# A change to a kernel

A Trainium2 kernel in Tile. Each change is traced through the code before it is run; then its result is given, and at the end why.

## The inputs

From the reference program:

~~~python
D_MODEL = 1024
BATCH = 1
SEQ = 2048
DEPTH = 2
N_A_LAYERS = DEPTH // 2
N_B_LAYERS = DEPTH - N_A_LAYERS
LRU_WIDTH = D_MODEL * 3 // 2
LRU_BLOCKS = 16
LRU_BLOCK_W = LRU_WIDTH // LRU_BLOCKS
CONV_WIDTH = 4
LRU_C = 8.0
N_Q_HEADS = 16
N_KV_HEADS = 2
GROUP = N_Q_HEADS // N_KV_HEADS
HEAD_DIM = 64
ATT_WIDTH = N_Q_HEADS * HEAD_DIM
WINDOW = 128
BLOCK = 128
EPS = 1e-6
kernel_name = "yoco_rglru_swa_sink_alibi_trunk"
_drawn_inputs = setup_inputs
def setup_inputs(seed: int = 0) -> dict:
    key = jax.random.key(seed)
    ks = jax.random.split(key, 20)
    nA, nB, R, D = N_A_LAYERS, N_B_LAYERS, LRU_WIDTH, D_MODEL
    f32 = jnp.float32
    nrm = lambda k, shape, s: jax.random.normal(k, shape, f32) * s
    x = jax.random.normal(ks[0], (BATCH, SEQ, D), f32)
    a_norm_g = 1.0 + nrm(ks[1], (nA, D), 0.02)
    a_w_in = nrm(ks[2], (nA, D, 2 * R), D ** -0.5)
    a_conv_w = nrm(ks[3], (nA, CONV_WIDTH, R), CONV_WIDTH ** -0.5)
    a_conv_b = nrm(ks[4], (nA, R), 0.01)
    a_gate_r_w = nrm(ks[5], (nA, LRU_BLOCKS, LRU_BLOCK_W, LRU_BLOCK_W), LRU_BLOCK_W ** -0.5)
    a_gate_r_b = nrm(ks[6], (nA, R), 0.01)
    a_gate_i_w = nrm(ks[7], (nA, LRU_BLOCKS, LRU_BLOCK_W, LRU_BLOCK_W), LRU_BLOCK_W ** -0.5)
    a_gate_i_b = nrm(ks[8], (nA, R), 0.01)
    a8 = jax.random.uniform(ks[9], (nA, R), f32, 0.9, 0.999)
    a0 = a8 ** (1.0 / LRU_C)
    a_lambda = jnp.log(a0) - jnp.log1p(-a0)
    a_w_out = nrm(ks[10], (nA, R, D), R ** -0.5)
    kv_norm_g = 1.0 + nrm(ks[11], (D,), 0.02)
    w_kv = nrm(ks[12], (D, 2 * N_KV_HEADS * HEAD_DIM), D ** -0.5)
    k_norm_g = 1.0 + nrm(ks[13], (HEAD_DIM,), 0.02)
    b_norm_g = 1.0 + nrm(ks[14], (nB, D), 0.02)
    b_w_in = nrm(ks[15], (nB, D, 2 * ATT_WIDTH), D ** -0.5)
    q_norm_g = 1.0 + nrm(ks[16], (nB, HEAD_DIM), 0.02)
    sinks = nrm(ks[17], (nB, N_Q_HEADS), 0.5)
    b_w_out = nrm(ks[18], (nB, ATT_WIDTH, D), ATT_WIDTH ** -0.5)
    return {"x": x, "a_norm_g": a_norm_g, "a_w_in": a_w_in, "a_conv_w": a_conv_w,
            "a_conv_b": a_conv_b, "a_gate_r_w": a_gate_r_w, "a_gate_r_b": a_gate_r_b,
            "a_gate_i_w": a_gate_i_w, "a_gate_i_b": a_gate_i_b, "a_lambda": a_lambda,
            "a_w_out": a_w_out, "kv_norm_g": kv_norm_g, "w_kv": w_kv, "k_norm_g": k_norm_g,
            "b_norm_g": b_norm_g, "b_w_in": b_w_in, "q_norm_g": q_norm_g, "sinks": sinks,
            "b_w_out": b_w_out}
def setup_inputs(seed=0):
    import zlib
    import numpy as np
    out = dict(_drawn_inputs(seed))
    spreads = {}
    factors = {'a_norm_g': 5.232,
     'a_gate_r_b': 8.0,
     'a_gate_i_b': 8.0,
     'kv_norm_g': 8.0,
     'k_norm_g': 8.0,
     'b_norm_g': 8.0,
     'q_norm_g': 8.0,
     'sinks': 64.0}
    for name, (base, spread) in spreads.items():
        noise = np.random.default_rng([zlib.crc32(name.encode()), seed]).standard_normal(out[name].shape)
        drawn = base * np.exp(spread * noise) if base else spread * noise
        out[name] = __import__('jax').numpy.asarray(drawn.astype(out[name].dtype))
    for name, factor in factors.items():
        out[name] = (out[name] * factor).astype(out[name].dtype)
    return out
~~~

## The kernel

This version passes the check below.

~~~python
import itertools
import math
from contextlib import ExitStack
import numpy as np
import concourse.bass as bass
import concourse.tile as tile
from concourse import mybir
from concourse.masks import make_identity
from concourse._compat import with_exitstack
F32 = mybir.dt.float32
F16 = mybir.dt.float16
BF16 = mybir.dt.bfloat16
I32 = mybir.dt.int32
U32 = mybir.dt.uint32
AF = mybir.ActivationFunctionType
ALU = mybir.AluOpType
AX = mybir.AxisListType
P = 128
S = 2048
D = 1024
R = 1536
NB = S // P
KD = D // P
KR = R // P
CH = 512
NCH = S // CH
NTRI = 4
HEADS = 16
HD = 64
EPS = 1e-6
GCOLS = 576
NEG = -3.0e38
GAP_QK, GAP_SOFT, GAP_PT, NORM_AT, SPLIT_AT = 700.0, 8000.0, 9500.0, 0, 5
RATE = (3, 2, 2, 2)
LN2_15 = 15.0 * math.log(2.0)
DEBUG = ()
@with_exitstack
def trunk(ctx, tc, x, wA, gw, par, gains, woA, wkv, wB, woB, vec, alib, out, dbg=None):
    nc = tc.nc
    dbg = dbg or {}
    act, dve, pool, pe = nc.scalar, nc.vector, nc.gpsimd, nc.tensor
    cp = ctx.enter_context(tc.tile_pool(name="cp", bufs=1))
    wp = ctx.enter_context(tc.tile_pool(name="wp", bufs=1))
    xpool = ExitStack()
    xp = xpool.enter_context(tc.tile_pool(name="xn", bufs=1))
    tmp = [xp]
    dr = ctx.enter_context(tc.tile_pool(name="dr", bufs=1, space=bass.MemoryType.DRAM))
    psA = ExitStack()
    tpb = [2]
    psum = [psA.enter_context(tc.tile_pool(name="psA", bufs=1, space=bass.MemoryType.PSUM))]
    id16 = xp.tile([P, P], F16, name="id16")
    make_identity(nc, id16)
    id32 = xp.tile([P, P], F32, name="id32")
    make_identity(nc, id32)
    ones = cp.tile([P, P], F32, name="ones")
    dve.memset(ones, 1.0)
    mhalf = cp.tile([P, HEADS], F32, name="mhalf")
    dve.memset(mhalf, -0.5)
    gain = xp.tile([P, 3 * KD], F32, name="gain")
    nc.sync.dma_start(gain, gains)
    gabs = xp.tile([P, 3 * KD], F32, name="gabs")
    dve.scalar_tensor_tensor(gabs, gain, -1.0, gain, ALU.mult, ALU.max)
    pr = xp.tile([P, KR, 8], F32, name="pr")
    nc.sync.dma_start(pr, par.rearrange("p (t c) -> p t c", c=8))
    yD = dr.tile([NB, P, KR, P], F32, name="yD")
    x1D = dr.tile([NB, P, D], F32, name="x1D")
    def pst(shape, dt, tag, name, bufs):
        return psum[0].tile(shape, dt, tag=tag, name=name, bufs=bufs)
    cnt = [0]
    def uniq(s):
        cnt[0] += 1
        return f"{s}_{cnt[0]}"
    def floor2(mx, n, keep):
        tp = pst([n, P], F32, "tp", uniq("f2t"), 2)
        pe.transpose(tp, mx, id32)
        m1 = xp.tile([n, 1], F32, tag="f2m", name=uniq("f2m"), bufs=2)
        dve.tensor_reduce(m1, tp, AX.X, ALU.max)
        m2 = xp.tile([n, 1], F32, tag="f2n", name=uniq("f2n"), bufs=2)
        dve.tensor_scalar(m2, m1, 1e-30, None, ALU.max)
        m3 = xp.tile([n, 1], F32, tag="f2o", name=uniq("f2o"), bufs=2)
        dve.tensor_scalar(m3.bitcast(U32), m2.bitcast(U32), 0x7F800000, None, ALU.bitwise_and)
        dg = xp.tile([n, n], F32, tag="f2d", name=uniq("f2d"), bufs=2)
        dve.tensor_scalar(dg, id32[:n, :n], m3, None, ALU.mult)
        bp = pst([P, n], F32, "tp", uniq("f2b"), 2)
        pe.matmul(bp, ones[:n, :], dg, start=True, stop=True)
        dve.tensor_copy(keep, bp)
    def col(name, n=1):
        return tmp[0].tile([P, n], F32, tag=f"{name}{n}", name=uniq(name), bufs=2)
    def mm(o, lhsT, rhs, start, stop):
        pe.matmul(o, lhsT, rhs, start=start, stop=stop, skip_group_check=True)
    cb2 = xp.tile([P, 2], F32, name="cb2")
    cneg = xp.tile([P, KR], F32, name="cneg")
    chalf = xp.tile([P, KR], F32, name="chalf")
    def conv_bounds():
        cabs = xp.tile([P, KR, 5], F32, name="cabs")
        dve.scalar_tensor_tensor(cabs, pr[:, :, 0:5], -1.0, pr[:, :, 0:5], ALU.mult, ALU.max)
        csum = xp.tile([P, KR], F32, name="csum")
        dve.tensor_reduce(csum, cabs[:, :, 0:4], AX.X, ALU.add)
        cmx = xp.tile([P, 2], F32, name="cmx")
        dve.tensor_reduce(cmx[:, 0:1], csum, AX.X, ALU.max)
        dve.tensor_reduce(cmx[:, 1:2], cabs[:, :, 4], AX.X, ALU.max)
        floor2(cmx, 2, cb2)
    def decay():
        nlam = xp.tile([P, KR], F32, name="nlam")
        lamv = pr[:, :, 7]
        dve.tensor_scalar(nlam, lamv, -1.0, None, ALU.mult)
        nal = xp.tile([P, KR], F32, name="nal")
        dve.tensor_tensor(nal, nlam, lamv, ALU.min)
        ee = xp.tile([P, KR], F32, name="ee")
        act.activation(ee, nal, AF.Exp)
        e2 = xp.tile([P, KR], F32, name="e2")
        dve.tensor_scalar(e2, ee, 2.0, None, ALU.add)
        e3 = xp.tile([P, KR], F32, name="e3")
        dve.reciprocal(e3, e2)
        sv = xp.tile([P, KR], F32, name="sv")
        dve.tensor_tensor(sv, ee, e3, ALU.mult)
        s2 = xp.tile([P, KR], F32, name="s2")
        dve.tensor_tensor(s2, sv, sv, ALU.mult)
        hn = xp.tile([P, KR], F32, name="hn")
        dve.tensor_scalar(hn, s2, 1.0 / 17.0, 1.0 / 15.0, ALU.mult, ALU.add)
        for d in (13, 11, 9, 7, 5, 3, 1):
            dve.tensor_tensor(hn, hn, s2, ALU.mult)
            dve.tensor_scalar(hn, hn, 1.0 / d, None, ALU.add)
        dve.tensor_tensor(hn, hn, sv, ALU.mult)
        sp = xp.tile([P, KR], F32, name="sp")
        dve.tensor_scalar(sp, nlam, 0.0, None, ALU.max)
        dve.scalar_tensor_tensor(sp, hn, 2.0, sp, ALU.mult, ALU.add)
        dve.tensor_scalar(cneg, sp, -8.0, None, ALU.mult)
        dve.tensor_scalar(chalf, sp, 4.0, None, ALU.mult)
    def wtile(name):
        return wp.tile([P, 2, 3072], F16, tag="W", name=name, bufs=4)
    def absmax_rows(src, nk, gcol, dest):
        a = col("amx", nk)
        dve.tensor_reduce(a, src, AX.X, ALU.max, apply_absolute_value=True)
        dve.tensor_tensor(a, a, gabs[:, gcol : gcol + nk], ALU.mult)
        dve.tensor_reduce(dest, a, AX.X, ALU.max)
    def row_scales(nk, gcol, inv):
        gs = col("gs", nk)
        dve.tensor_scalar(gs, gain[:, gcol : gcol + nk], inv, 16384.0, ALU.mult, ALU.mult)
        return gs
    def split_flat(src, scale, hi, lo):
        act.activation(hi, src, AF.Copy, scale=scale)
        dve.scalar_tensor_tensor(lo, src, scale, hi, ALU.mult, ALU.subtract)
    def rstd10(ss):
        var = col("var")
        dve.tensor_scalar(var, ss, 1.0 / D, EPS, ALU.mult, ALU.add)
        rs = col("rs")
        pool.tensor_tensor(rs, var, mhalf[:, 0:1], ALU.pow)
        r10 = col("r10")
        dve.tensor_scalar(r10, rs, 1024.0, None, ALU.mult)
        return r10
    def normalize(xb, hi, lo):
        ss = col("ss")
        act.activation(lo.bitcast(BF16), xb, AF.Square, accum_out=ss)
        split_flat(xb, rstd10(ss), hi, lo)
    def transpose_to(parts, dest):
        for w in range(2):
            tp = pst([P, KD, P], F16, "tp", uniq("xt"), tpb[0])
            for k in range(KD):
                pe.transpose(tp[:, k], parts[w][:, k * P : (k + 1) * P], id16)
            if w == 0:
                act.copy(dest[:, w], tp)
            else:
                dve.tensor_copy(dest[:, w], tp)
    def flip(src, dest):
        nc.sync.dma_start_transpose(dest, src)
    def run_side(side, n):
        for _ in range(n):
            if next(side, None) is None:
                return
    def drain(g):
        for _ in g or ():
            pass
    PASSES = ((0, 0), (0, 1), (1, 0))
    p1pool = ExitStack()
    p1 = p1pool.enter_context(tc.tile_pool(name="p1", bufs=1, side="right"))
    ymx = xp.tile([P, NCH, KR], F32, name="ymx")
    xnT = [xp.tile([P, 2 * KD * CH], F16, name=f"xnT{c}") for c in range(NCH)]
    xnV = [t.rearrange("p (w k n) -> p w k n", w=2, k=KD) for t in xnT]
    uhist = xp.tile([P, KR, 3], F32, name="uhist")
    hlast = xp.tile([P, KR], F32, name="hlast")
    def stx(name, shape, dt=F32):
        return p1.tile(shape, dt, tag="st", name=uniq(name), bufs=3)
    def load_x(c, b, dst):
        nc.sync.dma_start(dst, x[c * CH + b * P : c * CH + (b + 1) * P, :])
    def turn_x(c, b, parts):
        transpose_to(parts, xnV[c][:, :, :, b * P : (b + 1) * P])
    def xparts(i):
        if i % 2 == 0:
            t = p1.tile([P, 2, D], F16, tag="xhl", name=uniq("xhl"), bufs=1)
            return t[:, 0], t[:, 1]
        return tuple(p1.tile([P, D], F16, tag=f"ri{w}", name=uniq("xri"), bufs=4) for w in range(2))
    def norm_chunk(c):
        for b in range(CH // P):
            xb = stx("xb", [P, D])
            load_x(c, b, xb)
            yield 1
            t = p1.tile([P, 2, D], F16, tag="xhl", name=uniq("xhl"), bufs=1)
            normalize(xb, t[:, 0], t[:, 1])
            flip(t.rearrange("p w d -> p (w d)"), xnV[c].rearrange("p w k n -> p (w k) n")[:, :, b * P : (b + 1) * P])
            yield 1
    def prep_part(g, part, W):
        st = []
        for h in range(2):
            t = stx("st", [P, 4, 384])
            c0 = part * R + g * 384
            nc.sync.dma_start(
                t, wA[:, c0 : c0 + 384].rearrange("(k p) c -> p k c", p=P)[:, 4 * h : 4 * h + 4]
            )
            st.append(t)
        yield 1
        mx = col("mx", 2)
        for h in range(2):
            absmax_rows(st[h], 4, 4 * h, mx[:, h : h + 1])
            yield 1
        m = col("m")
        dve.tensor_reduce(m, mx, AX.X, ALU.max)
        pw = col("pw%d" % part)
        floor2(m, 1, pw)
        inv = col("inv")
        dve.reciprocal(inv, pw)
        gs = row_scales(KD, 0, inv)
        w = wtile(uniq("w")).rearrange("p a (k c) -> p a k c", k=KD)
        W["w%d" % part], W["p%d" % part] = w, pw
        for k in range(KD):
            split_flat(st[k // 4][:, k % 4], gs[:, k : k + 1], w[:, 0, k], w[:, 1, k])
            if k % 2:
                yield 1
    def prep_gates(g, W):
        st = stx("gst", [P, 2 * GCOLS])
        nc.sync.dma_start(st, gw[g])
        yield 1
        m = col("m")
        dve.tensor_reduce(m, st, AX.X, ALU.max, apply_absolute_value=True)
        yield 1
        pw = col("pwg")
        floor2(m, 1, pw)
        inv = col("inv")
        dve.reciprocal(inv, pw)
        sc = col("gsc")
        dve.tensor_scalar(sc, inv, 16384.0, None, ALU.mult)
        w = p1.tile([P, 2, 2, GCOLS], F16, tag="gw", name=uniq("gw"), bufs=2)
        for i in range(2):
            split_flat(st[:, i * GCOLS : (i + 1) * GCOLS], sc, w[:, 0, i], w[:, 1, i])
            yield 1
        W["gt"], W["pg"] = w, pw
    def scales_x(g, W):
        px = W["p0"]
        b1 = col("b1")
        dve.tensor_scalar(b1, px, cb2[:, 0:1], 4096.0, ALU.mult, ALU.mult)
        b2 = col("b2")
        dve.scalar_tensor_tensor(b2, cb2[:, 1:2], 2.0, b1, ALU.mult, ALU.add)
        pb = col("pb")
        dve.tensor_scalar(pb.bitcast(U32), b2.bitcast(U32), 0x7F800000, None, ALU.bitwise_and)
        ipb = col("ipb")
        dve.reciprocal(ipb, pb)
        cws = col("cws")
        dve.tensor_scalar(cws, ipb, px, 1.0 / 1024.0, ALU.mult, ALU.mult)
        cbs = col("cbs")
        dve.tensor_scalar(cbs, ipb, 16384.0, None, ALU.mult)
        cw = xp.tile([P, 3, 5], F32, tag="cwS", name=uniq("cwS"), bufs=2)
        dve.tensor_scalar(cw[:, :, 0:4], pr[:, 3 * g : 3 * g + 3, 0:4], cws, None, ALU.mult)
        dve.tensor_scalar(cw[:, :, 4:5], pr[:, 3 * g : 3 * g + 3, 4:5], cbs, None, ALU.mult)
        isig = col("isig")
        dve.tensor_scalar(isig, pb, 2.0**-14, None, ALU.mult)
        W["cw"], W["isig"], W["pb"] = cw, isig, pb
    def scales_g(W):
        rsc = col("rsc")
        dve.tensor_scalar(rsc, W["pb"], W["pg"], 2.0**-28, ALU.mult, ALU.mult)
        gsc = col("gsc2")
        dve.tensor_scalar(gsc, W["p1"], 2.0**-24, None, ALU.mult)
        W["rsc"], W["gsc"] = rsc, gsc
    def prep(g, W):
        yield from prep_part(g, 0, W)
        scales_x(g, W)
        yield from prep_part(g, 1, W)
        yield from prep_gates(g, W)
        scales_g(W)
    def proj(w, j, c, name):
        o = pst([P, CH], F32, "mm", name, 6)
        n = 0
        for wi, xi in PASSES:
            for k in range(KD):
                mm(o, w[:, wi, k, j * P : (j + 1) * P], xnV[c][:, xi, k, :], n == 0, n == 3 * KD - 1)
                n += 1
        return o
    def unit(g, c, W, last=False):
        xs, hls, gss = [], [], []
        def inx(j):
            t = 3 * g + j
            o = proj(W["w0"], j, c, uniq("pu"))
            u = p1.tile([P, CH + 3], F32, tag="u", name=uniq("u"), bufs=3)
            act.copy(u[:, 3:], o)
            if c == 0:
                pool.memset(u[:, 0:3], 0.0)
            else:
                pool.tensor_copy(u[:, 0:3], uhist[:, t])
            if c + 1 < NCH:
                pool.tensor_copy(uhist[:, t], u[:, CH : CH + 3])
            xc = p1.tile([P, CH], F32, tag="xc", name=uniq("xc"), bufs=4)
            cw = W["cw"]
            dve.tensor_scalar(xc, u[:, 0:CH], cw[:, j, 0:1], cw[:, j, 4:5], ALU.mult, ALU.add)
            for d in range(1, 4):
                dve.scalar_tensor_tensor(xc, u[:, d : d + CH], cw[:, j, d : d + 1], xc, ALU.mult, ALU.add)
            hl = p1.tile([P, 2, CH], F16, tag="hl", name=uniq("hl"), bufs=4)
            act.copy(hl[:, 0], xc)
            dve.tensor_tensor(hl[:, 1], xc, hl[:, 0], ALU.subtract)
            xs.append(xc)
            hls.append(hl)
        def ing(j):
            o = proj(W["w1"], j, c, uniq("pg"))
            gs = p1.tile([P, CH], F32, tag="gs", name=uniq("gs"), bufs=4)
            act.activation(gs, o, AF.Sigmoid, scale=W["gsc"])
            dve.scalar_tensor_tensor(gs, o, W["gsc"], gs, ALU.mult, ALU.mult)
            gss.append(gs)
        def gate(w):
            gt = W["gt"]
            o = [pst([P, CH], F32, "mm", uniq("pr"), 6) for _ in range(3)]
            for j in range(3):
                for n, (wi, xi) in enumerate(PASSES):
                    mm(o[j], gt[:, wi, w, j * P : (j + 1) * P], hls[j][:, xi], n == 0, False)
            for n, (wi, xi) in enumerate(PASSES):
                mm(o[0][96:128], gt[:, wi, w, 384:416], hls[1][:, xi], False, n == 2)
                mm(o[1][0:64], gt[:, wi, w, 416:480], hls[0][:, xi], False, n == 2)
            for n, (wi, xi) in enumerate(PASSES):
                mm(o[1][64:128], gt[:, wi, w, 480:544], hls[2][:, xi], False, n == 2)
                mm(o[2][0:32], gt[:, wi, w, 544:576], hls[1][:, xi], False, n == 2)
            row = []
            for j in range(3):
                t = 3 * g + j
                v = p1.tile([P, CH], F32, tag=f"ri{w}", name=uniq("ri"), bufs=4)
                act.activation(v, o[j], AF.Sigmoid, bias=pr[:, t, 5 + w : 6 + w], scale=W["rsc"])
                row.append(v)
            return row
        def decayed(ra):
            qs = []
            for j in range(3):
                t = 3 * g + j
                q = p1.tile([P, CH], F32, tag="q", name=uniq("q"), bufs=3)
                act.activation(q, ra[j], AF.Tanh, scale=chalf[:, t : t + 1])
                qs.append(q)
            for j in range(3):
                t = 3 * g + j
                act.activation(ra[j], ra[j], AF.Exp, scale=cneg[:, t : t + 1])
            for j in range(3):
                act.activation(qs[j], qs[j], AF.Sqrt)
            return qs
        def recur(j, a, i, q):
            t = 3 * g + j
            dve.scalar_tensor_tensor(i, xs[j], W["isig"], i, ALU.mult, ALU.mult)
            dve.scalar_tensor_tensor(q, a, 1.0, q, ALU.add, ALU.mult)
            dve.tensor_tensor(i, i, q, ALU.mult)
            h = p1.tile([P, CH], F32, tag="h", name=uniq("h"), bufs=2)
            init = 0.0 if c == 0 else hlast[:, t : t + 1]
            dve.tensor_tensor_scan(h, a, i, init, ALU.mult, ALU.add)
            if c + 1 < NCH:
                pool.tensor_copy(hlast[:, t : t + 1], h[:, CH - 1 : CH])
            return h
        def emit_y(j, h):
            t = 3 * g + j
            gs = gss[j]
            dve.tensor_tensor(gs, h, gs, ALU.mult)
            dve.tensor_reduce(ymx[:, c, t : t + 1], gs, AX.X, ALU.max, apply_absolute_value=True)
            pool.dma_start(
                yD[4 * c : 4 * c + 4, :, t, :].rearrange("b p n -> p b n"),
                gs.rearrange("p (b n) -> p b n", n=P),
            )
        for j in range(3):
            inx(j)
            yield 1
        if not last:
            for j in range(3):
                ing(j)
                yield 1
            r = gate(0)
            i = gate(1)
            q = decayed(r)
            for j in range(3):
                emit_y(j, recur(j, r[j], i[j], q[j]))
        else:
            ing(0)
            yield 1
            r = gate(0)
            i = gate(1)
            q = decayed(r)
            ing(1)
            yield 1
            ing(2)
            yield 1
            for j in range(3):
                emit_y(j, recur(j, r[j], i[j], q[j]))
    W0 = {}
    part0 = prep_part(0, 0, W0)
    xs2 = [wtile(f"xs{i}").rearrange("p a c -> p (a c)").bitcast(F32) for i in range(2)]
    xb0 = [xs2[b // 3][:, (b % 3) * D : (b % 3 + 1) * D] for b in range(6)]
    load_x(0, 0, xb0[0])
    load_x(0, 1, xb0[1])
    next(part0)
    load_x(0, 2, xb0[2])
    load_x(0, 3, xb0[3])
    parts = {}
    for b in range(4):
        parts[b] = xparts(b)
        normalize(xb0[b], *parts[b])
        if b > 0:
            turn_x(0, b - 1, parts[b - 1])
        if b < 2:
            next(part0)
        if b == 1:
            next(part0)
    turn_x(0, 3, parts[3])
    drain(part0)
    conv_bounds()
    scales_x(0, W0)
    def first_side():
        yield from prep_part(0, 1, W0)
        yield from prep_gates(0, W0)
        decay()
        scales_g(W0)
    def side0():
        for c in range(1, NCH):
            yield from norm_chunk(c)
            yield "chunk"
    def w_out_scale():
        omx = xp.tile([P, KR], F32, name="omx")
        for k in range(KR):
            st = stx("wst", [P, D])
            nc.sync.dma_start(st, woA[k * P : (k + 1) * P, :])
            yield 1
            dve.tensor_reduce(omx[:, k : k + 1], st, AX.X, ALU.max, apply_absolute_value=True)
        om = col("m")
        dve.tensor_reduce(om, omx, AX.X, ALU.max)
        yield 1
        floor2(om, 1, pwo)
        iwo = xp.tile([P, 1], F32, name="iwo")
        dve.reciprocal(iwo, pwo)
        dve.tensor_scalar(swo, iwo, 16384.0, None, ALU.mult)
    wo = []
    def w_out_prep(q):
        w = wtile(uniq("wo")).rearrange("p a (k c) -> p a k c", k=3)
        wo.append(w)
        for k in range(3):
            st = stx("wst", [P, D])
            nc.sync.dma_start(st, woA[(3 * q + k) * P : (3 * q + k + 1) * P, :])
            yield 1
            split_flat(st, swo, w[:, 0, k], w[:, 1, k])
    def y_scale(c):
        ym = col("m")
        dve.tensor_reduce(ym, ymx[:, c], AX.X, ALU.max)
        floor2(ym, 1, py[c])
        iy = col("iy")
        dve.reciprocal(iy, py[c])
        dve.tensor_scalar(sy[c], iy, 16384.0, None, ALU.mult)
        dve.tensor_scalar(cA[c], py[c], pwo, 2.0**-28, ALU.mult, ALU.mult)
    pwo = xp.tile([P, 1], F32, name="pwo")
    swo = xp.tile([P, 1], F32, name="swo")
    py, sy, cA = ([xp.tile([P, 1], F32, name=f"{n}{c}") for c in range(NCH)] for n in ("py", "sy", "cA"))
    W = W0
    for g in range(NTRI):
        Wn = {}
        if g == 0:
            side = itertools.chain(first_side(), side0())
        elif g + 1 < NTRI:
            side = prep(g + 1, Wn)
        else:
            side = itertools.chain(w_out_scale(), w_out_prep(0), w_out_prep(1))
        for c in range(NCH):
            last = g == NTRI - 1 and c == NCH - 1
            if last:
                drain(side)
                side = w_out_prep(2)
            if g == 0 and c == NCH - 1:
                side = prep(1, Wn)
            for _ in unit(g, c, W, last):
                run_side(side, RATE[g] if not (g == 0 and c == 0) else 5)
            if g == 0 and c + 1 < NCH:
                while next(side, "chunk") != "chunk":
                    pass
            if g == NTRI - 1 and not last and c > 0:
                y_scale(c - 1)
        drain(side)
        W = Wn
    y_scale(NCH - 2)
    drain(w_out_prep(3))
    y_scale(NCH - 1)
    p1pool.close()
    bw = ctx.enter_context(tc.tile_pool(name="bw", bufs=1, side="right", reuse_waits="tile"))
    wq = [bw.tile([P, 2, 2, 2 * D], F16, name=f"wq{i}") for i in range(4)]
    wk = bw.tile([P, 2, KD, 256], F16, name="wk")
    vecs = bw.tile([P, 144], F32, name="vecs")
    xT = [bw.tile([P, 2 * KD, P], F16, name=f"xT{i}") for i in range(2)]
    nc.sync.dma_start(vecs, vec)
    pB = {k: bw.tile([P, 1], F32, name=f"pw_{k}") for k in ("kv", "q", "g", "o")}
    swb = bw.tile([P, 1], F32, name="swb")
    def out_block(b):
        c = b // 4
        base = xnT[b % 3].bitcast(F32)
        yb = base[:, 0 : KR * P]
        nc.sync.dma_start(yb, yD[b].rearrange("p t n -> p (t n)"))
        xb = base[:, KR * P : KR * P + D]
        nc.sync.dma_start(xb, x[b * P : (b + 1) * P, :])
        h0 = 2 * (KR * P + D)
        yh = [xnT[b % 3][:, h0 + i * KR * P : h0 + (i + 1) * KR * P] for i in range(2)]
        split_flat(yb, sy[c], *yh)
        o = [pst([P, CH], F32, "mm", uniq("po"), 6) for _ in range(2)]
        for lo, hi in ((0, 9), (9, KR)):
            for n in range(2):
                i = 0
                for t in range(lo, hi):
                    for yi, wi in PASSES:
                        mm(
                            o[n],
                            yh[yi][:, t * P : (t + 1) * P],
                            wo[t // 3][:, wi, t % 3, n * CH : (n + 1) * CH],
                            t == 0 and yi == 0 and wi == 0,
                            t == KR - 1 and wi == 1,
                        )
                yield 1
        for n in range(2):
            xs_ = xb[:, n * CH : (n + 1) * CH]
            dve.scalar_tensor_tensor(xs_, o[n], cA[c], xs_, ALU.mult, ALU.add)
        pool.dma_start(x1D[b], xb)
    stg = [0]
    def bstage(n):
        stg[0] += 1
        return xnT[3].bitcast(F32)[:, (stg[0] % 2) * 2048 : (stg[0] % 2) * 2048 + n]
    def prep_rows(load, pieces, nk, gcol, key):
        mx = col("bmx", pieces)
        for i in range(pieces):
            st = load(i)[0]
            yield 1
            absmax_rows(st, nk, gcol + i * nk, mx[:, i : i + 1])
            yield 1
        m = col("m")
        dve.tensor_reduce(m, mx, AX.X, ALU.max)
        yield 1
        pw = pB[key]
        floor2(m, 1, pw)
        inv = col("inv")
        dve.reciprocal(inv, pw)
        for i in range(pieces):
            st, hi, lo = load(i)
            yield 1
            gs = row_scales(nk, gcol + i * nk, inv)
            for k in range(nk):
                split_flat(st[:, k], gs[:, k : k + 1], hi[:, k], lo[:, k])
                yield 1
    def load_kv(i):
        st = bstage(KD * 256).rearrange("p (k c) -> p k c", k=KD)
        nc.sync.dma_start(st, wkv.rearrange("(k p) c -> p k c", p=P))
        return st, wk[:, 0], wk[:, 1]
    def load_wB(half):
        def f(i):
            st = bstage(2 * D).rearrange("p (k c) -> p k c", k=2)
            nc.sync.dma_start(
                st, wB[2 * i * P : (2 * i + 2) * P, half * D : (half + 1) * D].rearrange("(k p) c -> p k c", p=P)
            )
            v = wq[i][:, :, :, half * D : (half + 1) * D]
            return st, v[:, 0], v[:, 1]
        return f
    def w_outB_scale():
        omb = col("omb", 4)
        for i in range(4):
            st = bstage(2 * D)
            nc.sync.dma_start(
                st.rearrange("p (k c) -> p k c", k=2),
                woB[2 * i * P : (2 * i + 2) * P, :].rearrange("(k p) c -> p k c", p=P),
            )
            yield 1
            dve.tensor_reduce(omb[:, i : i + 1], st, AX.X, ALU.max, apply_absolute_value=True)
        m = col("m")
        dve.tensor_reduce(m, omb, AX.X, ALU.max)
        yield 1
        floor2(m, 1, pB["o"])
        iwb = col("inv")
        dve.reciprocal(iwb, pB["o"])
        dve.tensor_scalar(swb, iwb, 16384.0, None, ALU.mult)
    side = itertools.chain(
        prep_rows(load_kv, 1, KD, KD, "kv"),
        prep_rows(load_wB(0), 4, 2, 2 * KD, "q"),
        prep_rows(load_wB(1), 4, 2, 2 * KD, "g"),
        w_outB_scale(),
    )
    for b in range(NB):
        for _ in out_block(b):
            run_side(side, 2 if b else 0)
        if b == NB - 3:
            drain(side)
            fx = xnT[3].bitcast(F32)[:, 0:D]
            nc.sync.dma_start(fx, x1D[0])
            fh = xnT[3][:, 2 * D : 4 * D]
            normalize(fx, fh[:, 0:D], fh[:, D : 2 * D])
            flip(fh, xT[0])
    xpool.close()
    psA.close()
    psum[0] = ctx.enter_context(tc.tile_pool(name="psB", bufs=1, space=bass.MemoryType.PSUM, reuse_waits="tile"))
    p3 = ctx.enter_context(tc.tile_pool(name="p3", bufs=1, reuse_waits="tile"))
    tmp[0] = p3
    wob = [wtile(uniq("wob")).rearrange("p a b -> p (a b)") for _ in range(3)]
    yhl = wob[2][:, 4 * D : 6 * D]
    ppx = wtile("ppx").rearrange("p a b -> p (a b)")
    xhl = ppx[:, 0 : 2 * D]
    pT = ppx[:, 2 * D : 4 * D].rearrange("p (w h n) -> p w h n", w=2, h=8)
    pU = ppx[:, 4 * D : 6 * D].rearrange("p (w h n) -> p w h n", w=2, h=8)
    def orow(wi, k):
        i = 3 * wi + k % 3 if k < 6 else 2 * wi + k - 6
        return wob[k // 3][:, i * D : (i + 1) * D]
    def prep_out():
        for k in range(KD):
            stw = p3.tile([P, D], F32, tag="f4", name=uniq("wst"), bufs=2)
            nc.sync.dma_start(stw, woB[k * P : (k + 1) * P, :])
            split_flat(stw, swb, orow(0, k), orow(1, k))
    gg = p3.tile([P, HD], F32, name="gg")
    dve.scalar_tensor_tensor(gg, vecs[:, 0:64], 0.125, vecs[:, 64:128], ALU.mult, ALU.mult)
    ggm = p3.tile([P, 1], F32, name="ggm")
    dve.tensor_reduce(ggm, gg, AX.X, ALU.max, apply_absolute_value=True)
    dve.tensor_scalar(ggm, ggm, 2.0**-20, None, ALU.max)
    pgg = p3.tile([P, 1], F32, name="pgg")
    dve.tensor_scalar(pgg.bitcast(U32), ggm.bitcast(U32), 0x7F800000, None, ALU.bitwise_and)
    igg = p3.tile([P, 1], F32, name="igg")
    dve.reciprocal(igg, pgg)
    gk = p3.tile([P, HD], F32, name="gk")
    dve.tensor_scalar(gk, gg, igg, 2048.0, ALU.mult, ALU.mult)
    qsc = p3.tile([P, HEADS], F32, name="qsc")
    ssc = p3.tile([P, HEADS], F32, name="ssc")
    for h in range(0, HEADS, 2):
        pool.memset(qsc[:, h : h + 2], 2.0 ** (4 + h // 2))
        pool.memset(ssc[:, h : h + 2], 2.0 ** -(15 + h // 2))
    dve.tensor_scalar(ssc, ssc, pgg, None, ALU.mult)
    iss = p3.tile([P, 1], F32, name="iss")
    dve.tensor_scalar(iss, igg, 2.0**15, None, ALU.mult)
    al = p3.tile([P, 2 * P], F32, name="al")
    nc.sync.dma_start(al, alib)
    dve.tensor_scalar(al, al, iss, None, ALU.mult)
    negt = p3.tile([P, P], F32, name="negt")
    pool.affine_select(negt, ones, [[1, P]], ALU.is_gt, 0.0, base=0, channel_multiplier=-1)
    mask = p3.tile([P, P], I32, name="mask")
    dve.tensor_copy(mask, negt)
    dve.tensor_scalar(negt, negt, NEG, None, ALU.mult)
    def eps_of(key, name):
        i = p3.tile([P, 1], F32, name=name + "i")
        dve.reciprocal(i, pB[key])
        e = p3.tile([P, 1], F32, name=name)
        dve.tensor_scalar(i, i, 2.0**24, None, ALU.mult)
        dve.tensor_tensor(e, i, i, ALU.mult)
        dve.tensor_scalar(e, e, EPS, None, ALU.mult)
        return e
    epsk = eps_of("kv", "epsk")
    epsq = eps_of("q", "epsq")
    gscB = p3.tile([P, 1], F32, name="gscB")
    dve.tensor_scalar(gscB, pB["g"], 2.0**-24, None, ALU.mult)
    cB = p3.tile([P, 1], F32, name="cB")
    dve.tensor_scalar(cB, pB["o"], pB["kv"], 2.0**-31, ALU.mult, ALU.mult)
    st = [dict() for _ in range(NB)]
    def proj3(o, xt, w, n0, n1):
        i = 0
        for xi, wi in PASSES:
            for k in range(KD):
                mm(o, xt[:, xi * KD + k, :], w(wi, k)[:, n0:n1], i == 0, i == 3 * KD - 1)
                i += 1
                if i % 4 == 0:
                    yield 4 * (n1 - n0) / 2.4
    def qrow(wi, k):
        return wq[k // 2][:, wi, k % 2, :]
    def kvrow(wi, k):
        return wk[:, wi, k, :]
    def fetch(b):
        xb = p3.tile([P, D], F32, tag="x1", name=uniq("x1"), bufs=4)
        nc.sync.dma_start(xb, x1D[b])
        st[b]["x1"] = xb
    def norm(b):
        normalize(st[b]["x1"], xhl[:, 0:D], xhl[:, D : 2 * D])
        flip(xhl, xT[b % 2])
    def project(b):
        d = st[b]
        xt = xT[b % 2]
        kv = pst([P, 256], F32, "mm", uniq("pkv"), 3)
        yield from proj3(kv, xt, kvrow, 0, 256)
        kn = p3.tile([P, 2, HD], F32, tag="kn", name=uniq("kn"), bufs=1)
        kss = col("kss", 2)
        for h in range(2):
            act.activation(kn[:, h], kv[:, h * 64 : h * 64 + 64], AF.Square, accum_out=kss[:, h : h + 1])
        kva = col("kva", 2)
        dve.tensor_scalar(kva, kss, 1.0 / HD, epsk, ALU.mult, ALU.add)
        rk = col("rk", 2)
        pool.tensor_tensor(rk, kva, mhalf[:, 0:2], ALU.pow)
        kd = p3.tile([P, 2, 2, 2, HD], F16, tag="kd", name=uniq("kd"), bufs=1)
        for h in range(2):
            dve.scalar_tensor_tensor(kn[:, h], kv[:, h * 64 : h * 64 + 64], rk[:, h : h + 1], gk, ALU.mult, ALU.mult)
        for r in range(2):
            act.copy(kd[:, :, 0, r], kn)
        for r in range(2):
            pool.tensor_tensor(kd[:, :, 1, r], kn, kd[:, :, 0, 0], ALU.subtract)
        kt = p3.tile([P, 2, 2, 2, P], F16, tag="kT", name=uniq("kT"), bufs=2)
        flip(
            kd.rearrange("p h w r d -> p (h w r d)"), kt.rearrange("p h w r n -> p (h w) r n")[:, :, 1, :]
        )
        if b == 0:
            pool.memset(kt[:, :, :, 0, :], 0.0)
        else:
            pool.tensor_copy(kt[:, :, :, 0, :], st[b - 1]["kT"][:, :, :, 1, :])
        d["kT"] = kt
        v32 = p3.tile([P, 2, HD], F32, tag="v32", name=uniq("v32"), bufs=2)
        act.activation(v32, kv[:, 128:256].rearrange("p (h d) -> p h d", h=2), AF.Copy, scale=2.0**-21)
        vt = p3.tile([P, 2, 2, 2, HD], F16, tag="vt", name=uniq("vt"), bufs=2)
        act.copy(vt[:, 0, :, 0], v32)
        pool.tensor_tensor(vt[:, 0, :, 1], v32, vt[:, 0, :, 0], ALU.subtract)
        vd = p3.tile([P, 2, HD], F32, tag="vd", name=uniq("vd"), bufs=1)
        if b == 0:
            pool.tensor_scalar(vd, v32, -1.0, None, ALU.mult)
        else:
            pool.tensor_tensor(vd, st[b - 1]["v32"], v32, ALU.subtract)
        act.copy(vt[:, 1, :, 0], vd)
        pool.tensor_tensor(vt[:, 1, :, 1], vd, vt[:, 1, :, 0], ALU.subtract)
        d["v32"], d["vt"] = v32, vt
        qn = p3.tile([P, HEADS, HD], F32, tag="f4", name=uniq("qn"), bufs=2)
        qh = p3.tile([P, HEADS, 2, HD], F16, tag="qh", name=uniq("qh"), bufs=1)
        sq = qh.rearrange("p h r d -> p (h r d)").bitcast(F32)
        qss = col("qss", HEADS)
        for n in range(2):
            o = pst([P, CH], F32, "mm", uniq("pq"), 3)
            yield from proj3(o, xt, qrow, n * CH, n * CH + CH)
            sl = qn[:, 8 * n : 8 * n + 8].rearrange("p h d -> p (h d)")
            act.activation(sq[:, n * CH : n * CH + CH], o, AF.Square)
            act.copy(sl, o)
        dve.tensor_reduce(qss, sq.rearrange("p (h d) -> p h d", d=HD), AX.X, ALU.add)
        qva = col("qva", HEADS)
        dve.tensor_scalar(qva, qss, 1.0 / HD, epsq, ALU.mult, ALU.add)
        rq = col("rq", HEADS)
        pool.tensor_tensor(rq, qva, mhalf, ALU.pow)
        rq2 = col("rq2", HEADS)
        pool.tensor_tensor(rq2, rq, qsc, ALU.mult)
        pool.tensor_tensor(qn, qn, rq2.unsqueeze(2).to_broadcast([P, HEADS, HD]), ALU.mult)
        d["qn"], d["qh"] = qn, qh
    def split_q(b):
        d = st[b]
        qn, qh = d["qn"], d["qh"]
        act.copy(qh[:, :, 0], qn)
        dve.tensor_tensor(qh[:, :, 1], qn, qh[:, :, 0], ALU.subtract)
        qT = p3.tile([P, HEADS, P], F16, tag="qT", name=uniq("qT"), bufs=1)
        flip(qh.rearrange("p h r d -> p (h r d)"), qT)
        d["qT"] = qT
    def project_gate(b):
        d = st[b]
        xt = xT[b % 2]
        gs = p3.tile([P, D], F32, tag="gs", name=uniq("gs"), bufs=2)
        for n in range(2):
            o = pst([P, CH], F32, "mm", uniq("pg"), 3)
            yield from proj3(o, xt, qrow, D + n * CH, D + n * CH + CH)
            sl = gs[:, n * CH : n * CH + CH]
            act.activation(sl, o, AF.Sigmoid, scale=gscB)
            dve.scalar_tensor_tensor(sl, o, gscB, sl, ALU.mult, ALU.mult)
        d["gs"] = gs
    def attend(b):
        d = st[b]
        qT, kt, vt, gs = d["qT"], d["kT"], d["vt"], d["gs"]
        s = p3.tile([P, HEADS, P], F32, tag="s", name=uniq("s"), bufs=1)
        rl = col("rl", HEADS)
        lsum = col("lsum", HEADS)
        mr = col("mr", HEADS)
        mt = col("mt", HEADS)
        bi = col("bi", HEADS)
        sk = col("sk", HEADS)
        gv = gs.rearrange("p (h d) -> p h d", d=HD)
        def soft(n):
            hs = slice(8 * n, 8 * n + 8)
            dve.tensor_tensor(mt[:, hs], mr[:, hs], ssc[:, hs], ALU.mult)
            dve.tensor_tensor(mt[:, hs], mt[:, hs], vecs[:, 128 + 8 * n : 136 + 8 * n], ALU.max)
            dve.tensor_scalar(bi[:, hs], mt[:, hs], -1.0, LN2_15, ALU.mult, ALU.add)
            for h in range(8 * n, 8 * n + 8):
                dve.tensor_scalar(s[:, h], s[:, h], ssc[:, h : h + 1], bi[:, h : h + 1], ALU.mult, ALU.add)
            act.activation(s[:, hs], s[:, hs], AF.Exp)
            dve.tensor_tensor(sk[:, hs], vecs[:, 128 + 8 * n : 136 + 8 * n], bi[:, hs], ALU.add)
            act.activation(sk[:, hs], sk[:, hs], AF.Exp)
        def norms(n):
            hs = slice(8 * n, 8 * n + 8)
            dve.tensor_reduce(lsum[:, hs], s[:, hs], AX.X, ALU.add)
            dve.tensor_tensor(lsum[:, hs], lsum[:, hs], sk[:, hs], ALU.add)
            dve.reciprocal(rl[:, hs], lsum[:, hs])
        def scale_gate(n):
            hs = slice(8 * n, 8 * n + 8)
            pool.tensor_tensor(gv[:, hs], gv[:, hs], rl[:, hs].unsqueeze(2).to_broadcast([P, 8, HD]), ALU.mult)
        def cut(n):
            hs = slice(8 * n, 8 * n + 8)
            ph = p3.tile([P, 2, 8, P], F16, tag="ph", name=uniq("ph"), bufs=2)
            dve.tensor_copy(ph[:, 0], s[:, hs])
            dve.tensor_tensor(ph[:, 1], s[:, hs], ph[:, 0], ALU.subtract)
            return ph
        def turn(n, ph):
            flip(ph.rearrange("p w h n -> p (w h n)"), pT.rearrange("p w h n -> p (w h) n"))
            for w in range(2):
                pool.affine_select(
                    pU[:, w], pT[:, w], [[0, 8], [-1, P]], ALU.is_gt, 0.0, base=0, channel_multiplier=1
                )
        def weigh(n, y):
            for q4 in range(2):
                o = pst([P, 4, 2, HD], F32, "po", uniq("po"), 2)
                for i in range(4):
                    h = 4 * q4 + i
                    of = o[:, i].rearrange("p a d -> p (a d)")
                    mm(of, pT[:, 0, h], vt[:, 0, n].rearrange("p a d -> p (a d)"), True, False)
                    mm(of, pU[:, 0, h], vt[:, 1, n].rearrange("p a d -> p (a d)"), False, False)
                    mm(o[:, i, 0], pT[:, 1, h], vt[:, 0, n, 0], False, False)
                    mm(o[:, i, 0], pU[:, 1, h], vt[:, 1, n, 0], False, True)
                c0 = n * CH + q4 * 256
                yv = y[:, c0 : c0 + 256].rearrange("p (h d) -> p h d", d=HD)
                act.copy(yv, o[:, :, 1])
                dve.tensor_tensor(yv, yv, o[:, :, 0], ALU.add)
                if q4 == 0:
                    yield 800
        for hp in range(8):
            o = pst([P, 2, 2 * P], F32, "s", uniq("s"), 3)
            for i in range(2):
                h = 2 * hp + i
                for w in range(2):
                    mm(o[:, i], qT[:, h], kt[:, h // 8, w].rearrange("p r n -> p (r n)"), w == 0, w == 1)
            sl = s[:, 2 * hp : 2 * hp + 2]
            act.copy(sl, o[:, :, P:])
            dve.copy_predicated(sl, mask.unsqueeze(1).to_broadcast([P, 2, P]), o[:, :, 0:P])
            if b == 0:
                dve.tensor_tensor(sl, sl, negt.unsqueeze(1).to_broadcast([P, 2, P]), ALU.add)
            for i in range(2):
                h = 2 * hp + i
                dve.tensor_tensor_reduce(
                    s[:, h], s[:, h], al[:, i * P : (i + 1) * P], 1.0, -3.4e38, ALU.add, ALU.max, mr[:, h : h + 1]
                )
            yield GAP_QK
            if hp == 3:
                soft(0)
                turn(0, cut(0))
                norms(0)
                scale_gate(0)
        soft(1)
        c1 = cut(1)
        norms(1)
        yield GAP_SOFT
        y = p3.tile([P, D], F32, tag="f4", name=uniq("y"), bufs=2)
        yield from weigh(0, y)
        turn(1, c1)
        scale_gate(1)
        yield GAP_PT
        yield from weigh(1, y)
        dve.tensor_tensor(y, y, gs, ALU.mult)
        ya = col("ya")
        dve.tensor_reduce(ya, y, AX.X, ALU.max, apply_absolute_value=True)
        dve.tensor_scalar(ya, ya, 1e-30, None, ALU.max)
        pyb = col("pyb")
        dve.tensor_scalar(pyb.bitcast(U32), ya.bitcast(U32), 0x7F800000, None, ALU.bitwise_and)
        iyb = col("iyb")
        dve.reciprocal(iyb, pyb)
        syb = col("syb")
        dve.tensor_scalar(syb, iyb, 16384.0, None, ALU.mult)
        co = col("co")
        dve.tensor_tensor(co, pyb, cB, ALU.mult)
        split_flat(y, syb, yhl[:, 0:D], yhl[:, D : 2 * D])
        d["co"] = co
        yT = p3.tile([P, 2 * KD, P], F16, tag="yT", name=uniq("yT"), bufs=1)
        flip(yhl, yT)
        d["yT"] = yT
    def finish(b):
        d = st[b]
        yT = d["yT"]
        for n in range(2):
            o = pst([P, CH], F32, "mm", uniq("pf"), 3)
            yield from proj3(o, yT, orow, n * CH, n * CH + CH)
            sl = d["x1"][:, n * CH : n * CH + CH]
            dve.scalar_tensor_tensor(sl, o, d["co"], sl, ALU.mult, ALU.add)
        pool.dma_start(out[b * P : (b + 1) * P, :], d["x1"])
    def between(b):
        if b + 3 < NB:
            fetch(b + 3)
        if b + 1 < NB:
            yield from project(b + 1)
        f = finish(b - 1) if b > 0 else iter(())
        for i, t in enumerate(f):
            if i == SPLIT_AT and b + 1 < NB:
                split_q(b + 1)
            yield t
        pg = project_gate(b + 1) if b + 1 < NB else iter(())
        for i, t in enumerate(pg):
            if i == SPLIT_AT and b == 0:
                split_q(1)
            if i == NORM_AT:
                norm(b + 2) if b + 2 < NB else None
            yield t
    def weave(main, fill):
        debt = 0.0
        for gap in main:
            debt += gap
            while fill is not None and debt > 0:
                t = next(fill, None)
                if t is None:
                    fill = None
                else:
                    debt -= t
        drain(fill)
    fetch(0)
    fetch(1)
    fetch(2)
    norm(1)
    drain(project(0))
    for i, t in enumerate(project_gate(0)):
        if i == SPLIT_AT:
            split_q(0)
    prep_out()
    for b in range(NB):
        weave(attend(b), between(b))
    drain(finish(NB - 1))
_OUTS = [((S, D), "float32")]
def _layout(inputs):
    f = lambda n: np.ascontiguousarray(np.asarray(inputs[n]), dtype=np.float32)
    wr, wi = f("a_gate_r_w")[0], f("a_gate_i_w")[0]
    gw = np.zeros((NTRI, P, 2, GCOLS), np.float32)
    for g in range(NTRI):
        for i, w in enumerate((wr, wi)):
            b = w[4 * g : 4 * g + 4]
            o = gw[g, :, i]
            o[0:96, 0:96] = b[0]
            o[96:128, 96:128] = b[1][0:32, 0:32]
            o[0:64, 128:192] = b[1][32:96, 32:96]
            o[64:128, 192:256] = b[2][0:64, 0:64]
            o[0:32, 256:288] = b[2][64:96, 64:96]
            o[32:128, 288:384] = b[3]
            o[0:64, 384:416] = b[1][32:96, 0:32]
            o[96:128, 416:480] = b[1][0:32, 32:96]
            o[0:32, 480:544] = b[2][64:96, 0:64]
            o[64:128, 544:576] = b[2][0:64, 64:96]
    par = np.zeros((P, KR, 8), np.float32)
    par[:, :, 0:4] = f("a_conv_w")[0].reshape(4, KR, P).transpose(2, 1, 0)
    for c, n in ((4, "a_conv_b"), (5, "a_gate_r_b"), (6, "a_gate_i_b"), (7, "a_lambda")):
        par[:, :, c] = f(n)[0].reshape(KR, P).T
    gains = np.concatenate(
        [g.reshape(KD, P).T for g in (f("a_norm_g")[0], f("kv_norm_g"), f("b_norm_g")[0])], axis=1
    )
    vec = np.broadcast_to(
        np.concatenate([f("q_norm_g")[0], f("k_norm_g"), f("sinks")[0]])[None, :], (P, 144)
    )
    slopes = np.exp2(-8.0 * np.arange(1, HEADS + 1, dtype=np.float32) / HEADS).astype(np.float32)
    q, j = np.arange(P)[:, None], np.arange(P)[None, :]
    dist = np.where(j <= q, q - j, q - j + P).astype(np.float32)
    alib = -slopes[None, :2, None] * dist[:, None, :]
    return {
        "x": f("x")[0],
        "wA": f("a_w_in")[0],
        "gw": gw.reshape(NTRI, P, 2 * GCOLS),
        "par": par.reshape(P, KR * 8),
        "gains": gains,
        "woA": f("a_w_out")[0],
        "wkv": f("w_kv"),
        "wB": f("b_w_in")[0],
        "woB": f("b_w_out")[0],
        "vec": vec,
        "alib": alib.reshape(P, 2 * P).astype(np.float32),
    }
def kernel(**inputs):
    import concourse.bacc as _bacc
    from concourse.bass_utils import run_bass_kernel_spmd as _run
    nc = _bacc.Bacc("TRN2", target_bir_lowering=False, num_devices=1)
    arrays, args = {}, []
    for name, a in _layout(inputs).items():
        a = np.ascontiguousarray(a)
        arrays[f"in_{name}_dram"] = a
        args.append(
            nc.dram_tensor(f"in_{name}_dram", a.shape, mybir.dt.from_np(a.dtype), kind="ExternalInput").ap()
        )
    for i, (shape, dtype) in enumerate(_OUTS):
        dt = mybir.dt.from_np(np.dtype(dtype))
        args.append(nc.dram_tensor(f"out_{i}_dram", shape, dt, kind="ExternalOutput").ap())
    with tile.TileContext(nc) as tc:
        trunk(tc, *args)
    r = _run(nc, [arrays], core_ids=[0])
    return r.results[0]["out_0_dram"].reshape(1, S, D)
~~~

## The check

Each version is built for the chip and then run in the instruction-level simulator with its race detector on. The run must end, and the outputs must be finite and agree with the reference within bounds. A version can fail by a data race, a semaphore race, a deadlock, NaN or inf, wrong values, a read of memory that it has not written, or a refusal by the build. The simulator fills memory that was never written with NaN and refuses most reads of bytes that still belong to an earlier tile. Tile gives a tile its slot at its first write; tiles of one tag take their slots in the order in which the code first writes them, while other ready work may be reordered; a deadlock over slots is found when the kernel is built.

## Change 1, to the kernel above

~~~diff
--- before.py
+++ after.py
@@ -605,11 +605,10 @@
     def orow(wi, k):
         i = 3 * wi + k % 3 if k < 6 else 2 * wi + k - 6
         return wob[k // 3][:, i * D : (i + 1) * D]
-    def prep_out():
-        for k in range(KD):
-            stw = p3.tile([P, D], F32, tag="f4", name=uniq("wst"), bufs=2)
-            nc.sync.dma_start(stw, woB[k * P : (k + 1) * P, :])
-            split_flat(stw, swb, orow(0, k), orow(1, k))
+    def prep_out(k):
+        stw = p3.tile([P, D], F32, tag="f4", name=uniq("wst"), bufs=2)
+        nc.sync.dma_start(stw, woB[k * P : (k + 1) * P, :])
+        split_flat(stw, swb, orow(0, k), orow(1, k))
     gg = p3.tile([P, HD], F32, name="gg")
     dve.scalar_tensor_tensor(gg, vecs[:, 0:64], 0.125, vecs[:, 64:128], ALU.mult, ALU.mult)
     ggm = p3.tile([P, 1], F32, name="ggm")
@@ -753,7 +752,7 @@
         d["gs"] = gs
     def attend(b):
         d = st[b]
-        qT, kt, vt, gs = d["qT"], d["kT"], d["vt"], d["gs"]
+        qT, kt, vt = d["qT"], d["kT"], d["vt"]
         s = p3.tile([P, HEADS, P], F32, tag="s", name=uniq("s"), bufs=1)
         rl = col("rl", HEADS)
         lsum = col("lsum", HEADS)
@@ -761,7 +760,6 @@
         mt = col("mt", HEADS)
         bi = col("bi", HEADS)
         sk = col("sk", HEADS)
-        gv = gs.rearrange("p (h d) -> p h d", d=HD)
         def soft(n):
             hs = slice(8 * n, 8 * n + 8)
             dve.tensor_tensor(mt[:, hs], mr[:, hs], ssc[:, hs], ALU.mult)
@@ -779,6 +777,7 @@
             dve.reciprocal(rl[:, hs], lsum[:, hs])
         def scale_gate(n):
             hs = slice(8 * n, 8 * n + 8)
+            gv = d["gs"].rearrange("p (h d) -> p h d", d=HD)
             pool.tensor_tensor(gv[:, hs], gv[:, hs], rl[:, hs].unsqueeze(2).to_broadcast([P, 8, HD]), ALU.mult)
         def cut(n):
             hs = slice(8 * n, 8 * n + 8)
@@ -829,18 +828,18 @@
                 soft(0)
                 turn(0, cut(0))
                 norms(0)
-                scale_gate(0)
         soft(1)
         c1 = cut(1)
         norms(1)
         yield GAP_SOFT
+        scale_gate(0)
         y = p3.tile([P, D], F32, tag="f4", name=uniq("y"), bufs=2)
         yield from weigh(0, y)
         turn(1, c1)
         scale_gate(1)
         yield GAP_PT
         yield from weigh(1, y)
-        dve.tensor_tensor(y, y, gs, ALU.mult)
+        dve.tensor_tensor(y, y, d["gs"], ALU.mult)
         ya = col("ya")
         dve.tensor_reduce(ya, y, AX.X, ALU.max, apply_absolute_value=True)
         dve.tensor_scalar(ya, ya, 1e-30, None, ALU.max)
@@ -869,20 +868,24 @@
     def between(b):
         if b + 3 < NB:
             fetch(b + 3)
-        if b + 1 < NB:
+        if 0 < b and b + 1 < NB:
             yield from project(b + 1)
-        f = finish(b - 1) if b > 0 else iter(())
-        for i, t in enumerate(f):
-            if i == SPLIT_AT and b + 1 < NB:
-                split_q(b + 1)
-            yield t
-        pg = project_gate(b + 1) if b + 1 < NB else iter(())
-        for i, t in enumerate(pg):
-            if i == SPLIT_AT and b == 0:
-                split_q(1)
-            if i == NORM_AT:
-                norm(b + 2) if b + 2 < NB else None
-            yield t
+        if b > 0:
+            if b == NB - 1:
+                yield from project_gate(b)
+            for i, t in enumerate(finish(b - 1)):
+                if i == SPLIT_AT and b + 1 < NB:
+                    split_q(b + 1)
+                yield t
+        if b + 2 < NB:
+            for i, t in enumerate(project_gate(b + 1)):
+                if i == NORM_AT:
+                    norm(b + 2)
+                if b == 0 and i == SPLIT_AT:
+                    split_q(1)
+                yield t
+                if b == 0 and i % 2 == 0:
+                    prep_out(i // 2) if i < 2 * KD else None
     def weave(main, fill):
         debt = 0.0
         for gap in main:
@@ -902,7 +905,7 @@
     for i, t in enumerate(project_gate(0)):
         if i == SPLIT_AT:
             split_q(0)
-    prep_out()
+    drain(project(1))
     for b in range(NB):
         weave(attend(b), between(b))
     drain(finish(NB - 1))
~~~

### Trace

1. The diff, hunk by hunk.
- `prep_out(k)` now handles one row block: one `stw` (tag "f4", bufs=2), one DMA from `woB`, and one `split_flat` into `orow(0, k)` and `orow(1, k)`, which are slices of `wob`.
- `attend` no longer reads `d["gs"]` at entry. `scale_gate` builds `gv` from `d["gs"]` when called.
- `scale_gate(0)` moves from the hp == 3 branch to after `yield GAP_SOFT`. The final product reads `d["gs"]`.
- `between`: `project(b + 1)` runs only for b > 0. `project_gate(b)` runs in `between(NB - 1)`. Gates for b + 1 run only while b + 2 < NB. `prep_out(i // 2)` runs after even yields when b is 0.
- Prefix: `prep_out()` is replaced by `drain(project(1))`.

2. Is `d["gs"]` always set before `scale_gate(0)`? Gate 0 is drained in the prefix, and gates 1 to 14 come from `between(0)` to `between(13)`. Gate 15 comes from `between(15)`, where it is the first filler because `project` and `fetch` are both skipped. Its cost is 12 yields of 4 * 512 / 2.4 = 853, about 10240. The main side has paid 8 * 700 + 8000 = 13600 by the time `GAP_SOFT` has been serviced. The generator is therefore resumed past its twelfth yield, and `d["gs"] = gs` executes before `scale_gate(0)` is emitted. The key exists.

3. Does gate 15 read live data? It reads `xT[15 % 2]` = `xT[1]`. `norm(15)`, issued in `between(13)`, wrote that buffer, and no `norm(17)` exists. The "gs" tag has two slots, and gs_15 follows gs_13's last read in `attend(13)`. This closes.

4. `project(1)` in the prefix reads `xT[1]`, filled by `norm(1)`, together with `st[0]["kT"]` and `st[0]["v32"]` from `project(0)`. Tags kT, vt and v32 have bufs=2, so blocks 0 and 1 coexist. qh has bufs=1, and qh_1 waits on the flip in `split_q(0)`, which is already emitted. `norm(2)` then overwrites `xT[0]` after project(0) and gate 0 have been emitted; Tile tracks that write-after-read.

5. Weave of b = 0 by hand. `between(0)` does `fetch(3)`, then project_gate(1).
- hp0: debt 700. i=0 performs norm(2) and yields, leaving -153.
- hp1: 547. prep_out(0), then i=1, leaving -306.
- hp2: 394. i=2, leaving -459.
- hp3: 241. prep_out(1), then i=3, leaving -612.
- hp4: 88. i=4, leaving -765.
- hp5: -65, so nothing runs.
- hp6: 635. prep_out(2), then i=5, which emits `split_q(1)`.
- hp7: 482. i=6.
- GAP_SOFT: prep_out(3), i=7, i=8, prep_out(4), i=9, i=10, prep_out(5), i=11, then exhaustion.

6. `split_q(1)` is emitted while hp7 of `attend(0)` still has to read qT_0, and qT has bufs=1. Is that a slot deadlock? The flip into qT_1 waits for the release of qT_0, which depends on the hp7 matmuls. Those matmuls need qT_0, kT_0 and an "s" bank; that bank is drained by `act.copy` and `copy_predicated` into the score tile. None of these depend on qT_1. Ready work may pass the blocked flip, so there is no cycle.

7. The f4 tag has first-write order qn_0, qn_1, stw 0 to 5, y_0. stw 0 needs qn_0's slot, which `split_q(0)` releases. A later stw needs either an earlier stw's slot or qn_1's. qn_1 is last read by the copy and subtract in `split_q(1)`, and neither depends on any stw. y_0 comes after all of them. No cycle is found here either.

8. How many k values does `prep_out` receive? The bound `i < 2 * KD` would allow i up to 15, hence k up to 7. The actual yields come from `proj3`: three PASSES times KD = 8 is 24 matmuls, and `if i % 4 == 0` gives 6 yields. `project_gate` calls it for n = 0 and 1, giving 12 yields, i = 0 to 11. Even values are 0, 2, 4, 6, 8, 10, so k = 0, 1, 2, 3, 4, 5. The guard never becomes false; the loop ends first. For b > 0 the condition `b == 0` blocks further calls, and the prefix no longer calls `prep_out`. k = 6 and k = 7 are never prepared.

9. Which bytes are missing? `orow(wi, k)` for k ≥ 6 gives index 2 * wi + k - 6 in `wob[2]`: (0,6) is 0, (0,7) is 1, (1,6) is 2, (1,7) is 3. That is columns 0 to 4D of `wob[2]`. Its only other writer is `yhl = wob[2][:, 4 * D : 6 * D]`, filled by the `split_flat` in attend, which covers columns 4D to 6D. Nothing writes the first 4D columns under this tile.

10. Who reads them? `finish(0)`, run in `between(1)`, calls `proj3(o, yT, orow, ...)`. In the first pass (0, 0), k runs 0 to 7, so at k = 6 the matmul takes `orow(0, 6)[:, 0:512]`. The slot is one of the four of tag "W"; these earlier held the `wo` tiles of layer A's output projection. Those bytes belong to an earlier tile, so this is a stale read rather than an honest value. It recurs in every finish call. It depends on no schedule, since no instruction anywhere makes the write.

11. Remaining places: rows k = 0 to 5 fill `wob[0]` and `wob[1]` entirely (3 rows times 2 planes each), and Tile orders them before `finish(0)`. `swb` is ready from the earlier stage. The x1 fetch order is unchanged. Moving `scale_gate(0)` later keeps it after `norms(0)` and before the final product, so its values stay the same.

12. Weighing: the qT and f4 slot pressures close without a cycle, and the gate moves are sound. The missing rows 6 and 7 of the output weights are certain on every schedule and are met at the first output projection. The forecast is a refused read of `wob[2]` bytes never written for that tile; wrong values or NaN would only be the consequence if that read were let through.

Verdict before the run: it reads memory that it has not written, or goes out of bounds (chance of passing: 2 in 100).

### Result

The version read memory that it had not written, or went out of bounds.

~~~text
RuntimeError: Attempt to read data for sbuf tensor wob_1060_7466 (id: 849) accessed memory that's potentially conflicting with
  - wo_956_5897 (line 131, id: 774)
~~~

## Trying a fix

Steps 8 and 9 found this fault. The refused tensor `wob_1060_7466` is `wob[2]`, whose rows 6 and 7 are never prepared. Line 131 and id 774 belong to `wo_956_5897`, an earlier tile of tag "W"; id 849 belongs to the `wob` tensor.

~~~diff
--- before.py
+++ after.py
@@ -887,4 +887,7 @@
                 if b == 0 and i % 2 == 0:
                     prep_out(i // 2) if i < 2 * KD else None
+            if b == 0:
+                for k in range(6, KD):
+                    prep_out(k)
     def weave(main, fill):
         debt = 0.0
~~~

The twelve yields still prepare rows 0 to 5; the new loop adds 6 and 7, filling the first 4D columns of `wob[2]` before `finish(0)`. By step 5 the generator ends during `GAP_SOFT`, so both new "f4" tiles precede `y_0` and wait only on earlier splits. No space is added. The remaining risk is a second fault in the moved gates or projections that the early stop hid, which the trace's accounts of their order make unlikely. Chance of passing: 90 in 100.

The patched version passed the check.

The patched version passed the check, which confirms that the two missing rows were the fault and shows that the check finds no second one behind it; it was not run on a chip. The patch cures the fault and keeps the change's moves. It gives up only the spacing of rows 6 and 7, emitted together after the last yield. That the refused tensor is `wob[2]` is inferred from the code; the message does not tell the three `wob` tiles apart.

## Why change 1 failed

The deciding rule is that the simulator refuses most reads of bytes which still belong to an earlier tile, and it refused this one; it comes from the message and the stated check. That the write is missing comes from the code. In the original kernel `for k in range(KD)` in `prep_out` protected these rows, whatever the number of yields elsewhere. By the code a chip would multiply by stale bytes and give wrong output (not run).

The trace in hindsight. The right cause was reached. Step 8 decided it by its count of the yields, step 9 found the unwritten columns, and step 10 the reader. Recounted, the weave of step 5 holds (-153, -306, -459, -612, -765, -65, then 635 and 482), as do the 12 yields of 853 and the 13600 of step 2. The first run reached a read, so the build found no slot deadlock, which settles the doubts of steps 6 and 7 for the failing version; the pass settles them for the patched version, with its two further "f4" tiles. No step rested on left-out lines. The trace named no second fault, and the patched version showed none.

To carry over. When a preparation loop is spread over the yields of another generator, count the actual yields and list every index the call receives; a guard's bound such as `i < 2 * KD` does not show that the loop reaches it.
